# A change to a kernel

A Trainium2 kernel in raw Bass. Each change is traced through the code before it is run; then its result is given, and at the end why.

## The inputs

From the reference program:

~~~python
D_MODEL = 1024
BATCH = 1
SEQ = 512
DEPTH = 1
POOL_WINDOWS = (2, 4, 8, 16)
POOL_GROUPS = len(POOL_WINDOWS)
POOL_WIDTH = D_MODEL // 2
POOL_GW = POOL_WIDTH // POOL_GROUPS
N_HEADS = 16
HEAD_DIM = 64
N_KV_GROUPS = 2
HPG = N_HEADS // N_KV_GROUPS
NSA_WIDTH = N_HEADS * HEAD_DIM
KV_WIDTH = N_KV_GROUPS * HEAD_DIM
CMP_LEN = 32
CMP_STRIDE = 16
CMP_HIDDEN = 256
SEL_BLOCK = 64
N_SEL = 16
WINDOW = 512
Q_BLOCK = 64
SEL_BONUS = 1e4
NEG_INF = -1e30
ROPE_THETA = 10000.0
D_FF = 4 * D_MODEL
RMS_EPS = 1e-6
IN_SIZES = (POOL_WIDTH, NSA_WIDTH, KV_WIDTH, KV_WIDTH, KV_WIDTH, KV_WIDTH, KV_WIDTH, KV_WIDTH, 3 * N_HEADS, 2 * D_MODEL)
N_IN = sum(IN_SIZES)
IN_SPLITS = tuple(int(v) for v in np.cumsum(IN_SIZES)[:-1])
N_FOX_HEADS = 8
N_SB_HEADS = 8
FOX_WIDTH = N_FOX_HEADS * HEAD_DIM
SB_WIDTH = N_SB_HEADS * HEAD_DIM
N_GROUPS = 4
EXPERTS_PER_GROUP = 4
N_EXPERTS = N_GROUPS * EXPERTS_PER_GROUP
TOP_K_EXPERTS = 2
D_FF_EXPERT = D_MODEL // 2
Q_BLOCK_2 = 128
N_MOD = 6
def setup_inputs(seed=0):
    out = dict(first_inputs(seed))
    for name, value in second_inputs(seed + 1).items():
        if name != "x":
            out[name + "_2"] = value
    return out
def setup_inputs(seed=0):
    import zlib
    import numpy as np
    out = dict(_drawn_inputs(seed))
    spreads = {}
    factors = {'pe_k': 8.0,
     'pe_v': 2.815,
     'ada_b_2': 3.143,
     'norm1_g_2': 8.0,
     'b_forget_2': 8.0,
     'norm2_g_2': 4.841,
     'router_group_b_2': 64.0,
     'router_expert_b_2': 8.0,
     'final_g_2': 7.649}
    for name, (base, spread) in spreads.items():
        noise = np.random.default_rng([zlib.crc32(name.encode()), seed]).standard_normal(out[name].shape)
        drawn = base * np.exp(spread * noise) if base else spread * noise
        out[name] = jnp.asarray(drawn.astype(out[name].dtype))
    for name, factor in factors.items():
        out[name] = (out[name] * factor).astype(out[name].dtype)
    return out
~~~

## The kernel

This version passes the check below. Parts that the changes do not touch are left out, as marked.

~~~python
from contextlib import ExitStack
import numpy as np
import concourse.bass as bass
from concourse import mybir
F32 = mybir.dt.float32
F32R = mybir.dt.float32r
BF16 = mybir.dt.bfloat16
I32 = mybir.dt.int32
U32 = mybir.dt.uint32
ALU = mybir.AluOpType
ACT = mybir.ActivationFunctionType
AX = mybir.AxisListType.X
S = 512
D = 1024
NEG = -1e30
EPS = 1e-6
NRAW = 5
NSPL = 4
# ... lines 19 to 21 left out
OFF = (0, 128, 384, 768)
# ... lines 23 to 29 left out
VG_MIX, VG_MLP, VG_FIN, V_PS, VG1, VG2, V_C, V_BF = 0, 8, 16, 24, 28, 36, 44, 52
# ... lines 31 to 33 left out
    def up(self, *keys):
        self.n += self.step
        for k in keys:
            self.at[k] = self.n
        return self.sem, self.step
# ... lines 39 to 55 left out
class Psum:
# ... lines 57 to 60 left out
        self.ring, self.last = {}, [None] * 8
    def take(self, key, banks):
        self.ring[banks] = self.ring.get(banks, 0) + 1
        i = banks[self.ring[banks] % len(banks)]
        self.bank[key], self.prev[key] = i, self.last[i]
        self.last[i] = key
        return self.aps[i]
    def __getitem__(self, key):
        return self.aps[self.bank[key]]
def flat(a):
    return a.rearrange("p a b -> p (a b)")
def hif(ap):
    return ap.bitcast(F32)
def make_plan(t):
    plan = []
    def whole(name, kind="split"):
        plan.extend((name, u, kind) for u in range(t[name].shape[0]))
# ... lines 78 to 92 left out
    ada = 0
# ... lines 94 to 106 left out
    moe0 = len(plan)
# ... lines 108 to 119 left out
def build_program(nc, t, ctx):
    def sb(name, shape, dt=F32):
        return ctx.enter_context(nc.sbuf_tensor(name, shape, dt))
    def mark(name, step=1):
        m = Mark(ctx.enter_context(nc.semaphore(name)), step)
        marks.append(m)
        return m
# ... lines 127 to 131 left out
    M = sb("M", [128, 8, S])
    PB = sb("PB", [128, 2, 1280])
    TB = sb("TB", [128, 3, 1280])
    PC = sb("PC", [128, 4, S])
    TAB = sb("TAB", [128, 2, S])
    VV = sb("VV", [128, 2, S])
    TMP = sb("TMP", [128, 4, S])
    identf = sb("identf", [128, 128])
    rotT = sb("rotT", [128, 128])
    onesf = sb("onesf", [128, 128])
# ... lines 142 to 149 left out
    vecs = sb("vecs", [128, 64])
    modt = sb("modt", [128, 48])
    gsc = sb("gsc", [128, 32])
    small = sb("small", [128, 64])
# ... lines 154 to 156 left out
    VBK = sb("VBK", [128, 4, 128])
    stat = sb("stat", [128, 3, 4, 4])
# ... lines 159 to 164 left out
    ps = Psum([ctx.enter_context(nc.psum_tensor(f"ps{i}", [128, 512], F32))[:, :] for i in range(8)])
    P = mark("pe_done")
    HI = mark("act_weights_hi")
    A = mark("act_done")
    LOV = mark("dve_weights_lo")
    V = mark("dve_done")
    LOP = mark("pool_weights_lo")
    G = mark("pool_done")
# ... lines 173 to 179 stand in the diff
    YS = [mark(f"unit_rows_stored{i}", 16) for i in range(2)]
    XE = [mark(f"extra_rows_landed{i}", 16) for i in range(2)]
    YE = [mark(f"extra_rows_stored{i}", 16) for i in range(2)]
    GAT = [mark(f"token_rows_landed{i}", 16) for i in range(4)]
    OUT = mark("out_stored", 16)
    EXTRA = mark("extra_units_over")
    plan, moe0, always = make_plan(t)
    IDX = {(name, u): n for n, (name, u, _) in enumerate(plan)}
# ... lines 188 to 200 stand in the diff
            spl[n], lo_by[n] = k % NSPL, "dve" if k in (0, 2) else "pool"
            if n >= moe0:
                lo_by[n] = "dve"
            spl_prev[n], sheld[k % NSPL] = sheld.get(k % NSPL), n
    LOADS, SPLITS = [[] for _ in plan], [[] for _ in plan]
# ... lines 206 to 216 stand in the diff
    def lo(n):
        return LOV(n) if lo_by[n] == "dve" else LOP(n)
    def freed(key):
        return A(("ev", key)) if ("ev", key) in A.at else V(("ev", key))
    def hi_half(act, n):
        act.wait_ge(*LANDED[slot[n]](n))
        if spl_prev[n] is not None:
            act.wait_ge(*P(("fed", spl_prev[n])))
        act.activation(RS[:, spl[n], 0, :], raws[slot[n]], ACT.Copy).then_inc(*HI.up(n))
    def lo_half(eng, n, mark):
        s = spl[n]
        eng.wait_ge(*HI(n))
        eng.tensor_tensor(RS[:, s, 1, :], raws[slot[n]], hif(RS[:, s, 0, :]), ALU.subtract).then_inc(*mark.up(n))
# ... lines 230 to 245 left out
    PN = [[PB[:, 0, :], PB[:, 1, :]], [TB[:, 2, :], flat(M[:, 4:7, :])[:, 0:1280]]]
    F2 = PB[:, 0, 0:1024].rearrange("p (g n) -> p g n", g=2)
    FP = (PB[:, 1, 0:992], TB[:, 0, 0:992])
    CW2 = TB[:, 2, 0:384].rearrange("p (c n) -> p c n", c=2)
    CTB = TB[:, 2, 384:508]
    MCB = TB[:, 2, 508:636]
    HIDS = [TB[:, 1, 0:256], TB[:, 1, 640:896]]
    HT = TB[:, 1, 256:512].rearrange("p (c n) -> p c n", c=2)
    T0, T1 = TB[:, 1, 512:574], TB[:, 1, 576:638]
    SCQ = [PB[:, 0, 0:512], PB[:, 0, 512:1024]]
    SCW = [PB[:, 1, 0:512], PB[:, 1, 512:1024]]
    gts = GTS.rearrange("p (i h b) -> p i h b", i=4, b=3)
    mcb = MCB.rearrange("p (i n) -> p i n", i=4)
    UU, UA, UB, UC = PB[:, 0, 0:512], PB[:, 0, 512:1024], PB[:, 1, 0:512], PB[:, 1, 512:1024]
# ... lines 260 to 266 stand in the diff
    VA = [VV[:, 0, :], VV[:, 1, :], TAB[:, 0, :], TAB[:, 1, :]]
    FB = [TMP[:, 0, :], TMP[:, 1, :]]
    ABT = TMP[:, :, :].rearrange("p a n -> p (a n)")[:, 0:1280]
    RW, RK, IO = flat(VBK[:, :, :])[:, 0:160], flat(KCZ[:, :, :])[:, 0:64], flat(VBK[:, :, :])[:, 160:288]
    G2, GF, G2B = flat(TAB[:, :, :]), flat(VV[:, :, :]), flat(TMP[:, 2:4, :])
# ... lines 272 to 274 left out
    HROWS = [PB[:, 0, 0:1024], PB[:, 1, 0:1024], TB[:, 0, 0:1024], TB[:, 1, 0:1024]]
    XIN, YOUT = [PB[:, 0, 0:1024], PB[:, 1, 0:1024]], [TB[:, 0, 0:1024], TB[:, 1, 0:1024]]
# ... lines 277 to 283 left out
    RB = (0, 1, 2, 3, 4, 5, 6)
# ... lines 285 to 293 left out
    def extra_units(eng, own, body):
# ... lines 295 to 297 left out
        before = [m.n for m in own]
# ... lines 299 to 307 left out
    def tensor(pe):
        ps.restart()
        def take(key, banks=ALL8):
            b = ps.take(key, banks)
            if ps.prev[key] is not None:
                pe.wait_ge(*freed(ps.prev[key]))
            return b
# ... lines 315 to 367 left out
        def spread(key, j, banks=ALL8):
            b = take(key, banks)
            pe.wait_ge(*V(("dg", key)))
            pe.matmul(b[:, :], onesf[:, :], TMP[:, j, :], start=True, stop=True).then_inc(*P.up(key))
# ... lines 372 to 395 left out
        def compress_in():
            for kv in range(2):
                b = take(("ch", kv), B67)
                pe.wait_ge(*V(("cmp", kv)))
                for c in range(4):
                    n = IDX["w_c", kv * 4 + c]
                    pe.wait_ge(*LANDED[slot[n]](n))
# ... lines 403 to 448 left out
        for i, u in enumerate(QKV):
            dense("w_qkv", u, RH, 0, 8, (lambda k: V(("h", k))) if i == 0 else None, RB6)
            if i == 1:
                pe.wait_ge(*LD["onesf"](0))
# ... lines 453 to 455 left out
                pe.wait_ge(*LD["identf"](0))
# ... lines 457 to 516 left out
        def nsa_scores(s):
# ... lines 518 to 522 left out
            for i in (3, 2, 0, 1):
                x, o = NBK[i]
                w = 128 * (i + 1)
                for a in range(2):
                    b = ps["ns", s, a, x] if o else take(("ns", s, a, x), (0, 1, 2, 3, 4, 5, 6))
                    h = slice(64 * a, 64 * a + 64)
                    pe.matmul(b[:, o:o + w], X[h, pr, 128 * i:128 * i + 128], Kd[h, br, pr // 4, 0:w], start=True,
# ... lines 530 to 535 stand in the diff
                    b = ps["ntp", s, a, x] if o else take(("ntp", s, a, x), (0, 1, 2, 3, 4, 5, 6))
                    for ii in range(j, 4):
                        c = OFF[ii] + 128 * j
                        last = pe.transpose(b[:, o + 128 * (ii - j):o + 128 * (ii - j) + 128],
                                            PN[s % 2][a][:, c:c + 128], identf[:, :])
                    if j != 1:
                        last.then_inc(*P.up(("ntp", s, a, x)))
        def nsa_values(s):
            pr, br = s // 2, s % 2
            if br == 0:
                b = take(("o", pr), (7,))
# ... lines 547 to 549 left out
                pe.matmul(b[:, :], VBK[:, 2 * (pr // 4) + pr % 2, :], PC[:, pr // 2, :], start=True, stop=False,
                          skip_group_check=True)
# ... lines 552 to 554 left out
            for j in range(4):
                x, _ = TPX[j]
                for a in range(2):
                    if j < 3:
                        pe.wait_ge(*freed(("ntp", s, a, x)))
                    last = pe.matmul(b[64 * a:64 * a + 64, 128 * j:512],
                                     VV[:, br, 128 * j + 64 * (pr // 4):128 * j + 64 * (pr // 4) + 64],
                                     TB[:, a, PACK[j]:PACK[j] + 512 - 128 * j], start=False, stop=False,
                                     skip_group_check=True)
# ... lines 564 to 571 left out
        def second_u(u):
            b = take(("yp", u))
            pe.wait_ge(*V(("uc", u)))
            pe.matmul(b[:, :], WP[:, 128 * u:128 * u + 128], UC, start=True, stop=True).then_inc(*P.up(("yp", u)))
        for m in range(8):
            if m >= 4:
                dense("w_u", m - 4, RH, 0, 8)
                if m == 4:
                    pe.wait_ge(*LD["wp"](0))
# ... lines 581 to 586 left out
        second_u(3)
        for m in range(8):
            dense("w_ga", m, RH, 0, 8)
            if m % 2 == 1:
# ... lines 591 to 608 stand in the diff
                if f == m == 0:
# ... lines 610 to 617 stand in the diff
        pe.wait_ge(*V(("sq3", 7)))
        row_sums(("rms", 3), RST)
        pe.wait_ge(*V(("sq4", 7)))
        row_sums(("rms", 4), SQ2)
# ... lines 622 to 653 left out
        def sb_suffix(m):
            SPt = PB[:, m % 2, :]
            pe.wait_ge(*G(("mk", m)))
            for j in (0, 1, 3, 2):
# ... lines 658 to 660 left out
                pe.matmul(b[:, o:o + w], ntri[:, :], SPt[:, PACK[j]:PACK[j] + w], start=False, stop=False,
                          skip_group_check=True)
# ... lines 663 to 665 left out
                last = pe.matmul(b[:, o:o + 128], identb[:, :], maskt[:, :], start=False, stop=True,
                                 skip_group_check=True)
                if j != 1:
                    last.then_inc(*P.up(("su", m, x)))
        def sb_values(n):
            b = take(("so", n // 2), (6, 7))
            for j in range(4):
                for m in (n - 3, n - 2):
# ... lines 674 to 678 left out
                    last = pe.matmul(b[r0:r0 + 64, 128 * j:512], VA[j][:, 64 * m:64 * m + 64],
                                     TB[:, m % 3, PACK[j]:PACK[j] + 512 - 128 * j], start=(j == 0), stop=False,
                                     skip_group_check=True)
# ... lines 682 to 706 left out
        pe.wait_ge(*LD["rw"](0))
# ... lines 708 to 725 left out
        for ii in range(4):
            last = pe.matmul(b[:, 64:80], onesb[:, :], MB[:, 16 * ii:16 * ii + 16], start=False, stop=(ii == 3),
                             skip_group_check=True)
# ... lines 729 to 746 left out
        def up(u, name, bi):
            d = XH[u % 2]
            b = take((name, u), (bi,))
            for c in range(4):
                n = IDX[name, (u, c)]
                s = spl[n]
                pe.wait_ge(*HI(n))
                for kk in range(2):
                    k = 2 * c + kk
                    if k in (0, 4) and name == "w_gate":
                        pe.wait_ge(*V(("xh", u, k // 4)))
                    xh, xlo = (d[:, x, k // 4, 128 * (k % 4):128 * (k % 4) + 128] for x in (0, 1))
                    wh, wl = (RS[:, s, x, 512 * kk:512 * kk + 512] for x in (0, 1))
                    pe.matmul(b[:, :], xh, wh, start=(k == 0), stop=False)
                    pe.matmul(b[:, :], xlo, wh, start=False, stop=False)
                    if kk == 0:
                        pe.wait_ge(*lo(n))
                    last = pe.matmul(b[:, :], xh, wl, start=False, stop=(k == 7))
                last.then_inc(*P.up(("fed", n), (name, u)))
# ... lines 766 to 805 left out
    def scalar(act):
        def evict(key, out, func=ACT.Copy, rows=slice(0, 128), cols=slice(0, 512), also=(), **kw):
            act.wait_ge(*P(key))
            act.activation(out, ps[key][rows, cols], func, **kw).then_inc(*A.up(("ev", key), *also))
        def square(tag, k, out, **kw):
            act.activation(out, X[:, k, :], ACT.Square, **kw).then_inc(*A.up((tag, k)))
        def root(key, col, src=None):
            act.wait_ge(*P(key))
            act.activation(NR[:, col:col + 4], ps[key][:, 0:4], ACT.Sqrt, bias=small[:, 0:1], scale=1.0 / D).then_inc(
                *A.up(("ev", key)))
        act.dma_start(vecs[:, :], t["vecs"]).then_inc(*LD["vecs"].up(0))
        act.wait_ge(*LD["vecs"](0))
        for k in range(8):
            if k % 2 == 0:
                act.wait_ge(*XL[k // 2](0))
            act.activation(RH[:, 0, k, :], X[:, k, :], ACT.Copy, scale=GM_VECS(VG_MIX, k)).then_inc(*A.up(("h", k)))
# ... lines 822 to 872 left out
        def attend(tag, N, added, first, done):
            for n in range(N + 3):
                if n % 2 == 0 and n >= 4:
                    done(n - 3)
                if n < N:
                    for i in (3, 2, 1, 0):
                        w = 128 * (i + 1)
                        pd = PB[:, n % 2, OFF[i]:OFF[i] + w]
# ... lines 881 to 889 left out
                        if added:
                            act.activation(pd, pd, ACT.Exp, bias=mx, scale=-1.0, accum_out=sm).then_inc(
                                *A.up((tag + "ex", n, i)))
                        else:
                            act.activation(pd, ps[key][:, 0:w], ACT.Exp, bias=mx, accum_out=sm).then_inc(
                                *A.up((tag + "ex", n, i), ("ev", key)))
                if 1 <= n <= N:
# ... lines 897 to 899 left out
                    for bi, c, w, js in ((4, 0, 512, (0,)), (5, 512, 512, (1, 3)), (6, 1024, 256, (2,))):
                        key = (tag + "tp", m, bi)
                        act.wait_ge(*P(key))
                        act.activation(TB[:, m % 3, c:c + w], ps.aps[bi][:, 0:w], ACT.Copy).then_inc(
                            *A.up(("ev", key), *[(tag + "T", m, j) for j in js]))
        for n in range(18):
            for a in range(2 if n < 16 else 0):
                for i in (3, 2, 0, 1):
                    pd = PN[n % 2][a][:, OFF[i]:OFF[i] + 128 * (i + 1)]
# ... lines 909 to 916 stand in the diff
                act.activation(RA[:, 0, k, :], ps["o", k], ACT.Copy).then_inc(*A.up(("oh", k)))
        act.wait_ge(*P(("nsc", 15, 1, 1)))
        for i in range(4):
            act.dma_start(X[:, 2 * i:2 * i + 2, :], t["xT"][:, 2 * i:2 * i + 2, :]).then_inc(*XL[i].up(1))
        act.wait_ge(*P(("npv", 15)))
        act.dma_start(WP, t["w_pool"]).then_inc(*LD["wp"].up(0))
        act.dma_start(ICT, t["ict"]).then_inc(*LD["ict"].up(0))
# ... lines 924 to 926 left out
        def scaled_y(u):
            evict(("yp", u), PC[:, u, :], scale=GM_VECS(V_PS, u))
# ... lines 929 to 940 left out
        for u in range(4):
            act.wait_ge(*A(("ev", ("yp", u))))
            act.activation(RA[:, 0, u, :], PC[:, u, :], ACT.Copy).then_inc(*A.up(("yh", u)))
        def merged_hi(k, tag):
            act.wait_ge(*G((tag + "sum", k)))
            act.activation(RH[:, 0, k, :], M[:, k, :], ACT.Copy).then_inc(*A.up((tag, k)))
# ... lines 947 to 957 left out
        for m in range(8):
# ... lines 959 to 969 left out
            act.activation(RA[:, 0, m, :], X[:, m, :], ACT.Copy, scale=GM_VECS(VG_MLP, m)).then_inc(*A.up(("ha", m)))
        act.dma_start(ADB, t["adab"]).then_inc(*LD["adab"].up(0))
        act.activation(CA, vecs[:, V_C:V_C + 8], ACT.Sigmoid).then_inc(*A.up("ca"))
        for f in range(4):
            for m in range(8):
                splits_act(act, IDX["w_ff1", 8 * f + m])
                if f == m == 0:
                    root(("rms", 2), 0)
                    evict(("rmsb", 2), RST)
# ... lines 979 to 984 left out
                act.activation(TMP[:, i, :], ps["w_ff1", 8 * f + m], ACT.Relu).then_inc(*A.up(("relu", 8 * f + m)))
                act.wait_ge(*V(("ff", 8 * f + m)))
                if m == 0:
                    act.wait_ge(*P(("fed", IDX["w_ff2", 8 * f - 1] if f else IDX["w_out", 7])))
# ... lines 989 to 998 stand in the diff
                    act.wait_ge(*V(("ev", ("w_ff2", 24 + m))))
                    if m == 0:
                        act.wait_ge(*V(("ff", 31)))
                        square("sq3a", 0, RST)
                        square("sq4a", 0, SQ2, scale=GM_VECS(VG_FIN, 0))
                    else:
# ... lines 1005 to 1008 left out
                        square("sq4a", m, TMP[:, m % 2, :], scale=GM_VECS(VG_FIN, m))
# ... lines 1010 to 1013 left out
        act.activation(NR[:, 4:8], NR[:, 4:8], ACT.Sqrt, bias=small[:, 0:1], scale=1.0 / D).then_inc(*A.up("n2r"))
        for k in range(8):
            act.wait_ge(*V(("h2w", k)))
            act.activation(RH[:, 0, k, :], TMP[:, k % 4, :], ACT.Identity, bias=modt[:, k:k + 1]).then_inc(
                *A.up(("h2", k)))
        def fin_z(name, u, scale, free):
            act.wait_ge(*P((name, u)))
            if free is not None:
                act.wait_ge(*free)
# ... lines 1023 to 1029 stand in the diff
        splits_act(act, IDX["w2_fa", 0])
        act.wait_ge(*V(("h2", 7)))
        evict(("w2_fa", 0), TMP[0:8, 0, :], ACT.Identity, slice(0, 8), bias=vecs[0:8, V_BF:V_BF + 1], also=["fy"])
        act.wait_ge(*A("fy"))
        act.activation(TMP[0:8, 1, :], TMP[0:8, 0, :], ACT.Abs).then_inc(*A.up("fabs"))
        act.wait_ge(*A("fabs"))
        act.activation(TMP[0:8, 1, :], TMP[0:8, 1, :], ACT.Exp, scale=-1.0).then_inc(*A.up("fexp"))
        act.wait_ge(*A("fexp"))
        act.activation(TMP[0:8, 1, :], TMP[0:8, 1, :], ACT.Ln, bias=small[0:8, 1:2]).then_inc(*A.up("fln"))
        act.wait_ge(*V("fscan"))
        act.dma_start(t["nf"], TMP[0:8, 3, :]).then_inc(*LD["nf"].up(0))
# ... lines 1041 to 1045 left out
        def fox_done(m):
            if m % 2 == 1:
                act.wait_ge(*P(("fpv", m)))
                act.activation(RA[:, 0, m // 2, :], ps["fo", m // 2], ACT.Copy).then_inc(*A.up(("oh2", m // 2)))
# ... lines 1050 to 1057 left out
        def sb_logs(n):
# ... lines 1059 to 1066 left out
            act.activation(ABT, ABT, ACT.Exp, scale=-1.0).then_inc(*A.up(("absexp", n)))
            act.wait_ge(*A(("absexp", n)))
            act.activation(ABT, ABT, ACT.Ln, bias=small[:, 1:2]).then_inc(*A.up(("absln", n)))
        def sb_weights(m):
            if m >= 3:
                act.wait_ge(*P(("sbv", m - 3)))
            for x in (0, 1, 2):
# ... lines 1074 to 1076 left out
                act.activation(TB[:, m % 3, o:o + w], ps["z", m, x][:, 0:w], ACT.Exp).then_inc(
# ... lines 1078 to 1081 left out
        for n in range(10):
# ... lines 1083 to 1086 left out
            if n >= 3 and n % 2 == 1:
                k = n // 2
                act.wait_ge(*P(("so", k)))
                act.activation(RA[:, 0, 3 + k, :], ps["so", k], ACT.Copy).then_inc(*A.up(("sh", k)))
# ... lines 1091 to 1113 left out
        act.dma_start(RW, t["rw"]).then_inc(*LD["rw"].up(0))
        act.dma_start(RK, t["rk"]).then_inc(*LD["rk"].up(0))
        act.dma_start(IO, t["io"]).then_inc(*LD["io"].up(0))
        for k in (6, 7):
            merged_hi(k, "mg2")
        one_row = lambda a: a.rearrange("(o n) -> o n", o=1).broadcast_to([128, 1024])
        for m in range(8):
# ... lines 1121 to 1124 left out
            else:
                if m >= 3:
                    act.wait_ge(*G(("sq5", m - 2)))
                elif m == 1:
                    act.wait_ge(*G(("mg2sum", 7)))
# ... lines 1130 to 1136 stand in the diff
        for k in range(8):
            act.wait_ge(*V(("htw", k)))
            act.activation(M[:, k, :], M[:, k, :], ACT.Identity, bias=modt[:, 24 + k:25 + k]).then_inc(*A.up(("ht", k)))
        evict("logits", TMP[0:20, 0, :], ACT.Identity, slice(0, 20), bias=vecs[0:20, V_BF + 1:V_BF + 2])
        for i in range(4):
            evict(("hr", i, 1), HROWS[i][:, 512:1024])
# ... lines 1143 to 1153 left out
        def prep(u):
            for hf in range(2):
# ... lines 1156 to 1158 left out
                act.activation(XH[u % 2][:, 0, hf, :], ps["xt", u, hf], ACT.Copy).then_inc(*A.up(("xh", u, hf)))
# ... lines 1160 to 1165 left out
        def experts(u0, u1):
# ... lines 1167 to 1173 left out
            for u in range(u0, u1):
# ... lines 1175 to 1189 left out
                act.activation(AH[u % 2][:, 0, :], ps["at", u], ACT.Copy).then_inc(*A.up(("ah", u)))
# ... lines 1191 to 1194 left out
        act.activation(small[:, 24:25], small[:, 1:2], ACT.Sqrt).then_inc(*A.up("root0"))
        def normed(i):
            act.wait_ge(*V(("q3", i)))
            act.activation(OB[i][0], OB[i][0], ACT.Copy, scale=small[:, 16 + i:17 + i]).then_inc(*A.up(("q4", i)))
        for i in range(4):
            act.wait_ge(*V(("y2", i)))
            act.activation(OB[i][1], OB[i][0], ACT.Square, accum_out=small[:, 16 + i:17 + i]).then_inc(*A.up(("q1", i)))
            act.wait_ge(*A(("q1", i)))
            act.activation(small[:, 16 + i:17 + i], small[:, 16 + i:17 + i], ACT.Sqrt, bias=small[:, 0:1],
                           scale=1.0 / D).then_inc(*A.up(("fin", i)))
            if i in (1, 2):
                normed(i - 1)
    def vector(dve):
        def tt(out, a, b, op, *keys):
            dve.tensor_tensor(out, a, b, op).then_inc(*V.up(*keys))
        def after(*keys):
            for k in keys:
                dve.wait_ge(*V(k))
# ... lines 1213 to 1219 left out
        dve.memset(small[:, 0:1], EPS).then_inc(*V.up("eps"))
        dve.memset(small[:, 1:2], 1.0).then_inc(*V.up("const"))
# ... lines 1222 to 1228 left out
        dve.memset(VBK[:, :, :], 0.0).then_inc(*V.up("vbk0"))
# ... lines 1230 to 1255 left out
        def blocks(u):
# ... lines 1257 to 1270 left out
            for lp in range(16):
                o = FP[kv][:, lp * 62:lp * 62 + 62].rearrange("p (g n) -> p g n", g=2)
                dve.tensor_scalar(o, F2[:, :, 2 * lp:2 * lp + 481:16], PE2[:, kv * 16 + lp:kv * 16 + lp + 1], None,
                                  ALU.add).then_inc(*V.up(("cmp", kv)))
# ... lines 1275 to 1383 left out
        def attend(tag, N, added, weight, done):
            for n in range(N + 3):
# ... lines 1386 to 1412 left out
                for i in range(4):
                    w = 128 * (i + 1)
                    pd = PB[:, n % 2, OFF[i]:OFF[i] + w]
# ... lines 1416 to 1419 left out
        def nsa_shift(n):
# ... lines 1421 to 1425 left out
            for i in (3, 2, 0, 1):
                x, o = NBK[i]
                w = 128 * (i + 1)
                for a in range(2):
                    dve.wait_ge(*P(("nsc", n, a, 0 if i == 2 else i)))
                    dve.tensor_tensor_reduce(out=PN[n % 2][a][:, OFF[i]:OFF[i] + w], in0=ps["ns", n, a, x][:, o:o + w],
                                             in1=MZ[:, 512 - w:512], scale=-1.0, scalar=3e38, op0=ALU.add, op1=ALU.min,
                                             accum_out=stat[:, 0, 2 * (n % 2) + a, i:i + 1]).then_inc(
# ... lines 1434 to 1441 left out
        def nsa_out(n, a, x):
            key = ("ntp", n, a, x)
            dve.wait_ge(*P(key))
            dve.tensor_copy(TB[:, a, 512 * x:512 * x + 512], ps[key]).then_inc(*V.up(("ev", key)))
# ... lines 1446 to 1479 left out
        def pooled(u):
            w = (2, 4, 8, 16)[u]
            dve.wait_ge(*P(("w_u", u)))
            if u:
                dve.wait_ge(*P(("yp", u - 1)))
# ... lines 1485 to 1493 left out
            if u == 0:
                dve.wait_ge(*LD["ict"](0))
# ... lines 1496 to 1549 left out
        def ada_unit(u):
# ... lines 1551 to 1554 left out
            J, k, half = u // 16, (u % 16) // 2, u % 2
            acc = ACC[2 * J + half]
            dve.wait_ge(*LANDED[slot[n]](n))
            if k == 0:
                dve.tensor_scalar(acc, raws[slot[n]], CA[:, 0:1], None, ALU.mult).then_inc(*V.up(("ada", u)))
                return
            after(("ada", u - 2))
            dve.scalar_tensor_tensor(acc, raws[slot[n]], CA[:, k:k + 1], acc, ALU.mult, ALU.add).then_inc(
                *V.up(("ada", u)))
        for f in range(4):
            for m in range(8):
# ... lines 1566 to 1577 left out
                tt(TMP[:, 2 + i, :], TMP[:, i, :], ps["w_ff1", x], ALU.mult, ("ev", ("w_ff1", x)))
                after(("ev", ("w_ff1", x)))
                tt(TMP[:, 2 + i, :], TMP[:, 2 + i, :], RST, ALU.mult, ("ff", x))
                if i == 0:
# ... lines 1582 to 1602 stand in the diff
                if f == 3 and m == 7:
                    last_square("sq3", G(("sq3", 6)))
                if f == 3 and m:
                    dve.wait_ge(*A(("sq4a", m)))
                    if m > 1:
                        after(("sq4", m - 1))
                    tt(SQ2, SQ2, TMP[:, m % 2, :], ALU.add, ("sq4", m))
# ... lines 1610 to 1654 left out
        dve.tensor_tensor_scan(TMP[0:8, 3, :], TMP[0:8, 2, :], TMP[0:8, 0, :], 0.0, ALU.add, ALU.add).then_inc(
# ... lines 1656 to 1665 left out
                dve.tensor_copy(VA[i], ps[name, i]).then_inc(*V.up(("ev", (name, i))))
# ... lines 1667 to 1675 left out
        def sb_softplus(n):
# ... lines 1677 to 1679 left out
            for x, o, w in SEGS:
                dve.scalar_tensor_tensor(PB[:, n % 2, o:o + w], ps["z", n, x][:, 0:w], 0.0, ABT[:, o:o + w], ALU.max,
                                         ALU.add).then_inc(*V.up(("sps", n)))
# ... lines 1683 to 1705 left out
        for m in range(8):
            splits_dve(dve, IDX["w2_out", m])
            dve.wait_ge(*P(("w2_out", m)))
            dve.scalar_tensor_tensor(X[:, m, :], ps["w2_out", m], modt[:, 16 + m:17 + m], X[:, m, :], ALU.mult,
                                     ALU.add).then_inc(*V.up(("ev", ("w2_out", m))))
            if m == 7:
                last_square("sq5", G(("sq5", 6)))
        dve.wait_ge(*LD["g2r"](0))
        dve.wait_ge(*LD["g2b"](0))
# ... lines 1715 to 1793 left out
        dve.tensor_tensor_scan(xi, xe, xa, 0.0, ALU.add, ALU.add).then_inc(*chain())
# ... lines 1795 to 1807 left out
        dve.wait_ge(*LD["io"](0))
# ... lines 1809 to 1883 left out
        dve.wait_ge(*LD["gfb"](0))
        for i in range(4):
            A_, B_ = OB[i]
            dve.wait_ge(*GAT[i](1))
            for hf in range(2):
                h = slice(512 * hf, 512 * hf + 512)
                dve.wait_ge(*P(("xr", i, hf)))
                dve.scalar_tensor_tensor(A_[:, h], A_[:, h], WK[:, 0, i:i + 1], ps["xr", i, hf], ALU.mult,
                                         ALU.add).then_inc(*V.up(("y1", i)))
            after(("y1", i))
            dve.scalar_tensor_tensor(A_, B_, WK[:, 1, i:i + 1], A_, ALU.mult, ALU.add).then_inc(*V.up(("y2", i)))
# ... lines 1895 to 1897 left out
    def gpsimd(pool):
        def tt(out, a, b, op, *keys):
            pool.tensor_tensor(out, a, b, op).then_inc(*G.up(*keys))
# ... lines 1901 to 1906 left out
        def fin(u):
            v = pend[0]
            if v is not None and v < 8:
# ... lines 1910 to 1914 left out
                tt(TMP[:, 2 + v % 2, :], TMP[:, v % 2, :], TAB[:, 0, :], ALU.mult, ("ropec", v))
# ... lines 1916 to 1921 left out
            if i == 6:
                for c in range(8):
                    splits_pool(pool, IDX["w_c", c])
        fin(None)
# ... lines 1926 to 1932 stand in the diff
        def merged_sum(name, gate, m, tag):
            pool.wait_ge(*V((tag + "b", m)))
            tt(M[:, m, :], M[:, m, :], TMP[:, m % 4, :], ALU.add, (tag + "sum", m))
        def merged_lo(k, tag):
# ... lines 1937 to 2040 left out
        pool.wait_ge(*LD["gfb"](0))
# ... lines 2042 to 2044 left out
    def sync(sp):
        def late(n):
            name, (u, c), _ = plan[n]
            j = u - 16
            if j not in unit_of:
                unit_of[j] = sp.value_load(EXI[0:1, j:j + 1], min_val=0, max_val=15)
            return t[name][bass.ds(unit_of[j], 1), c, :, :].rearrange("a p n -> (a p) n")
# ... lines 2052 to 2058 stand in the diff
                    sp.wait_ge(*P(("hr", 3, 1)))
                else:
                    sp.wait_ge(*A(("sh", 4)))
                    sp.wait_ge(*V(("ev", ("so", 4))))
            elif before is not None and plan[before][0] == "ada":
                sp.wait_ge(*V(("ada", plan[before][1])))
            elif before is not None and plan[before][2] == "raw":
                sp.wait_ge(*P(("fed", before)))
            elif before is not None:
                sp.wait_ge(*lo(before))
# ... lines 2069 to 2074 left out
            sp.dma_start(raws[r], src).then_inc(*LANDED[r].up(n))
# ... lines 2076 to 2079 left out
        def const(name, dst):
            sp.dma_start(dst, t[name]).then_inc(*LD[name].up(0))
        unit_of = {}
        for i in range(4):
            sp.dma_start(X[:, 2 * i:2 * i + 2, :], t["xT"][:, 2 * i:2 * i + 2, :]).then_inc(*XL[i].up(0))
# ... lines 2085 to 2097 left out
        for n in range(first_ff, first_sb):
            loads(plan[n][:2])
            if plan[n][0] == "w_ff1" and zeroed < 2 * NUNIT - 16:
                if zeroed == 0:
                    sp.wait_ge(*V("zeros"))
                u = zeroed
                dst = t["xs"][128 * u:128 * u + 128, :] if u < NUNIT else t["ys"][128 * (u - 7):128 * (u - 7) + 128, :]
                sp.dma_start(dst, ZEROS).then_inc(*ZERO.up("all"))
                zeroed += 1
        def forget_row(n):
            if n >= 2:
                sp.wait_ge(*V(("fmx", n - 2, 0)))
            sp.dma_start(FB[n % 2], t["nf"][n:n + 1, :].broadcast_to([128, 512])).then_inc(*LD[f"fb{n % 2}"].up(n))
        sp.wait_ge(*LD["nf"](0))
# ... lines 2112 to 2117 left out
        def extra():
            for n in range(always, len(plan)):
                loads(plan[n][:2])
            for i in range(2):
                sp.wait_ge(*XE[i](max(u for u in range(16, NUNIT) if u % 2 == i)))
                sp.wait_ge(*YE[i](max(u for u in range(16, NUNIT) if u % 2 == i)))
            for m in LANDED:
                sp.wait_ge(m.sem, m.n)
        extra_units(sp, [], extra)
        sp.nop().then_inc(*EXTRA.up(0))
        for i in range(4):
            if i < 2:
                sp.wait_ge(*G(("q5", i)))
                sp.dma_start(t["out"][0, 128 * i:128 * i + 128, :], OB[i][1]).then_inc(*OUT.up("all"))
                continue
            for hf in range(2):
                h = slice(512 * hf, 512 * hf + 512)
                sp.wait_ge(*V(("o", i, hf)))
                sp.dma_start(t["out"][0, 128 * i:128 * i + 128, h], OB[i][1][:, h]).then_inc(*OUT.up("all"))
        sp.wait_ge(*OUT("all"))
# ... lines 2138 to 2160 left out
def cols(v, n):
    return np.asarray(v).reshape(n, 128).T
def constants():
# ... lines 2164 to 2190 left out
    c["ctb"] = np.concatenate([np.tile(co, (2, 2)), np.tile(si, (2, 2))], axis=1)
# ... lines 2192 to 2194 left out
    c["ict"] = np.tile(np.concatenate([1.0 / np.minimum(np.arange(16) + 1, w) for w in (2, 4, 8, 16)]).astype(f), (128, 1))
    rk = np.zeros((128, 64), f)
    rk[:, 0:16] = np.tile(np.array([4, 3, 2, 1], f), 4)
# ... lines 2198 to 2200 left out
    c["io"] = np.tile(np.arange(128, dtype=f), (128, 1))
    return c
def layout(i):
# ... lines 2204 to 2242 left out
    rw = np.concatenate([np.asarray(i["router_group_w_2"])[0], np.asarray(i["router_expert_w_2"])[0]], axis=1)
# ... lines 2244 to 2251 left out
def build(nc, arrays):
    t = {}
    for name, a in arrays.items():
        t[name] = nc.dram_tensor(f"in_{name}", a.shape, mybir.dt.from_np(a.dtype), kind="ExternalInput").ap()
# ... lines 2256 to 2262 stand in the diff
    import concourse.bacc as bacc
    from concourse.bass_utils import run_bass_kernel_spmd
    nc = bacc.Bacc("TRN2", target_bir_lowering=False, num_devices=1)
    arrays = layout(inputs)
# ... lines 2267 to 2269 left out
~~~

## The check

Each version is built for the chip and then run in the instruction-level simulator with its race detector on. The run must end, and the outputs must be finite and agree with the reference within bounds. A version can fail by a data race, a semaphore race, a deadlock, NaN or inf, wrong values, a read of memory that it has not written, or a refusal by the build. The simulator fills memory that was never written with NaN and refuses most reads of bytes that still belong to an earlier tile.

## Change 1, to the kernel above

~~~diff
--- before.py
+++ after.py
@@ -173,7 +173,7 @@
     XL = [mark(f"x_landed{i}", 16) for i in range(4)]
     LD = {n: mark(f"landed_{n}", 16) for n in (
         "vecs", "onesf", "identf", "rotT", "tab", "ntri", "nones", "sltm", "maskb", "maskz", "maskt", "pe2", "mcb", "cw2",
-        "ctb", "wp", "ict", "mod", "adab", "nf", "fb0", "fb1", "rw", "rk", "io", "g2r", "g2b", "gfb")}
+        "ctb", "wp", "ict", "mod", "modt", "adab", "nf", "fb0", "fb1", "rw", "rk", "io", "g2r", "g2b", "gfb")}
     ZERO = mark("slots_zeroed", 16)
     SCAT = mark("rows_scattered", 16)
     XS = [mark(f"unit_rows_landed{i}", 16) for i in range(2)]
@@ -188,13 +188,17 @@
     raws = [RAW[:, i, :] for i in range(NRAW)] + [RAW2[:, i, :] for i in range(8)]
     raws += [flat(M[:, 2 * j:2 * j + 2, :]) for j in range(4)] + [flat(PC[:, 2:4, :]), TB[:, 2, 0:1024]]
     NWIDE = NRAW + 14
-    wide = [NWIDE - 1, NWIDE - 2] + list(range(NRAW, NRAW + 8)) + [(moe0 + i) % NRAW for i in range(NRAW)]
+    raws += [PB[:, 0, 0:1024], PB[:, 1, 0:1024], TB[:, 0, 0:1024], TB[:, 1, 0:1024]]
+    NADA = len(raws) - NWIDE
+    before = [sum(p[0] != "ada" for p in plan[:n]) for n in range(moe0 + 1)]
+    wide = [NWIDE - 1, NWIDE - 2] + list(range(NRAW, NRAW + 8)) + [(before[moe0] + i) % NRAW for i in range(NRAW)]
     wide += list(range(NRAW + 8, NWIDE - 2))
-    LANDED = [mark(f"raw_landed{i}", 16) for i in range(NWIDE)]
+    LANDED = [mark(f"raw_landed{i}", 16) for i in range(len(raws))]
     slot, raw_prev, held = {}, {}, {}
     spl, spl_prev, sheld, lo_by = {}, {}, {}, {}
     for n, (name, u, kind) in enumerate(plan):
-        r = slot[n] = n % NRAW if n < moe0 else wide[(n - moe0) % NWIDE]
+        r = wide[(n - moe0) % NWIDE] if n >= moe0 else NWIDE + u % NADA if name == "ada" else before[n] % NRAW
+        slot[n] = r
         raw_prev[n], held[r] = held.get(r), n
         if kind == "split":
             k = len(spl)
@@ -206,11 +210,18 @@
     nl, nsp = 2, 2
     for n in range(len(plan)):
         end = always if n < always else len(plan)
-        ahead = n + 4 if n < moe0 - 5 else n + 14 if n < moe0 else n + NWIDE - 1
+        if n < moe0 - 5:
+            ahead, kinds = n, [0, 0]
+            while ahead + 1 < moe0 and kinds[plan[ahead + 1][0] == "ada"] < (NRAW - 1, NADA - 1)[
+                    plan[ahead + 1][0] == "ada"]:
+                ahead += 1
+                kinds[plan[ahead][0] == "ada"] += 1
+        else:
+            ahead = n + 14 if n < moe0 else n + NWIDE - 1
         while nl <= min(ahead, end - 1):
             LOADS[n].append(nl)
             nl += 1
-        while nsp <= min(n + NSPL - 1, end - 1):
+        while nsp < end and sum(plan[i][2] == "split" for i in range(n + 1, nsp + 1)) < NSPL:
             if plan[nsp][2] == "split":
                 SPLITS[n].append(nsp)
             nsp += 1
@@ -260,7 +271,8 @@
     WP, ICT = TB[:, 0, 0:512], TB[:, 1, 0:64]
     CA = small[:, 8:16]
     ACC = [flat(M[:, 2 * j:2 * j + 2, :]) for j in range(4)] + [flat(PC[:, 2 * j:2 * j + 2, :]) for j in range(2)]
-    G2ROW = PC[:, 0, :]
+    MROW = [TAB[:, 0, :], TAB[:, 1, :], VV[:, 0, :]]
+    MT = flat(VBK[:, :, :])[0:48, 0:128]
     ZEROS = TB[:, 2, 0:1024]
     ADB = RT[:, 512:560]
     QA = KB = PC
@@ -530,6 +542,7 @@
                               stop=True).then_inc(*P.up(("nsc", s, a, i)))
         def nsa_turn(s):
             for a in range(2):
+                pe.wait_ge(*A(("npt", s, a)))
                 pe.wait_ge(*G(("npt", s, a)))
                 for j in (0, 1, 3, 2):
                     x, o = TPX[j]
@@ -591,18 +604,14 @@
                 dense("w_pp", m // 2, RA, 0, 4, (lambda k: V(("ya", k))) if m == 1 else None)
         for m in range(8):
             dense("w_out", m, RH, 0, 8, (lambda k: V(("mg", k)) if k % 2 == 0 else G(("mg", k))) if m == 0 else None)
-        def modulation():
-            b = take("modt", (7,))
-            pe.wait_ge(*V(("ada", 47)))
-            for j in range(40):
-                last = pe.matmul(b[:, j:j + 1], ACC[j // 8][:, 128 * (j % 8):128 * (j % 8) + 128], onesf[:, 0:1],
-                                 start=True, stop=True)
-            last.then_inc(*P.up("modt"))
-            b = take("g2row", (7,))
-            for c in range(2):
-                last = pe.matmul(b[32 * c:32 * c + 1, :], onesf[:, 0:1], ACC[5][:, 512 * c:512 * c + 512], start=True,
-                                 stop=True, skip_group_check=True)
-            last.then_inc(*P.up("g2row"))
+        def modulation(J):
+            b = take(("ada", J), (7,))
+            pe.wait_ge(*V(("ada", 16 * J + 15)))
+            for c in range(4):
+                last = pe.matmul(b[32 * c:32 * c + 1, :], onesf[:, 0:1],
+                                 ACC[2 * J + c // 2][:, 512 * (c % 2):512 * (c % 2) + 512], start=True, stop=True,
+                                 skip_group_check=True)
+            last.then_inc(*P.up(("ada", J)))
         for f in range(4):
             for m in range(8):
                 dense("w_ff1", 8 * f + m, RA, 0, 8, (lambda k: V(("ha", k))) if f == m == 0 else None, RB)
@@ -610,8 +619,12 @@
                     pe.wait_ge(*V(("sq2", 7)))
                     row_sums(("rms", 2), RST, RB)
                     spread(("rmsb", 2), 3, RB)
-                if f == 3 and m == 1:
-                    modulation()
+                if f and m == 1:
+                    modulation(f - 1)
+            if f == 3:
+                b = take("modt", RB)
+                pe.wait_ge(*LD["modt"](0))
+                pe.transpose(b[:, 0:48], MT, identf[0:48, 0:48]).then_inc(*P.up("modt"))
             for m in range(8):
                 dense("w_ff2", 8 * f + m, RH, 0, 8,
                       (lambda k: V(("ft", 8 * f + k)) if k % 2 == 0 else G(("ft", 8 * f + k))) if m == 0 else None, RB)
@@ -909,8 +922,14 @@
                     mx, sm = (stat[:, x, 2 * (n % 2) + a, i:i + 1] for x in (0, 1))
                     act.wait_ge(*V(("nmx", n, a, i)))
                     act.activation(pd, pd, ACT.Exp, bias=mx, scale=-1.0, accum_out=sm).then_inc(*A.up(("nex", n, a, i)))
-            for a in range(2 if 1 <= n <= 16 else 0):
-                evict(("ntp", n - 1, a, 2), TB[:, a, 1024:1280], cols=slice(0, 256))
+            for a in range(2):
+                if n < 16:
+                    act.wait_ge(*V(("nwt", n, a)))
+                    pd = PN[n % 2][a][:, OFF[3]:OFF[3] + 512]
+                    act.activation(pd, pd, ACT.Copy, scale=stat[:, 2, 2 * (n % 2) + a, 3:4]).then_inc(
+                        *A.up(("npt", n, a)))
+                if 1 <= n <= 16:
+                    evict(("ntp", n - 1, a, 2), TB[:, a, 1024:1280], cols=slice(0, 256))
             if n >= 3 and n % 2 == 1:
                 k = n // 2 - 1
                 act.wait_ge(*P(("npv", n - 2)))
@@ -989,10 +1008,15 @@
                 act.activation(RH[:, 0, m, :], TMP[:, 2 + i, :], ACT.Copy).then_inc(*A.up(("fh", 8 * f + m)))
                 if 16 * f + m < 48:
                     splits_act(act, IDX["ada", 16 * f + m])
-            if f == 3:
-                for c in range(2):
-                    act.wait_ge(*V(("g2row", c)))
-                    act.dma_start(t["mod"][c:c + 1, :], G2ROW[32 * c:32 * c + 1, :]).then_inc(*LD["mod"].up(c))
+                if f and m == 3:
+                    for c in range(4):
+                        act.wait_ge(*V(("mrow", f - 1, c)))
+                        act.dma_start(t["mod"][4 * f - 4 + c:4 * f - 3 + c, :], MROW[f - 1][32 * c:32 * c + 1, :]).then_inc(
+                            *LD["mod"].up((f - 1, c)))
+                if f == 3 and m == 6:
+                    act.wait_ge(*LD["mod"]((2, 3)))
+                    act.dma_start(MT, t["mod"].rearrange("a b -> (a b)").rearrange("(m p) -> m p", p=128)).then_inc(
+                        *LD["modt"].up(0))
             for m in range(8):
                 splits_act(act, IDX["w_ff2", 8 * f + m])
                 if f == 3:
@@ -1023,7 +1047,6 @@
             act.activation(M[0:64, 2 * u, :], ps[name, u][0:64, :], ACT.Copy, scale=scale).then_inc(*A.up((name, u)))
             act.activation(M[64:128, 2 * u + 1, :], ps[name, u][64:128, :], ACT.Copy, scale=scale).then_inc(
                 *A.up(("ev", (name, u))))
-        act.wait_ge(*LD["mod"](1))
         for u in range(4):
             splits_act(act, IDX["w2_qa", u])
             evict(("w2_qa", u), QA[:, u, :], scale=0.125)
@@ -1130,7 +1153,7 @@
                 square("sq5a", m, TMP[:, m % 2, :])
             if m == 2:
                 act.wait_ge(*P(("so", 4)))
-                act.dma_start(G2, one_row(t["mod"].rearrange("a b -> (a b)"))).then_inc(*LD["g2r"].up(0))
+                act.dma_start(G2, one_row(t["mod"][10:12, :].rearrange("a b -> (a b)"))).then_inc(*LD["g2r"].up(0))
                 act.dma_start(G2B, one_row(t["g2b"])).then_inc(*LD["g2b"].up(0))
                 act.dma_start(GF, one_row(t["final_g"])).then_inc(*LD["gfb"].up(0))
         root(("rms", 5), 0)
@@ -1582,21 +1605,23 @@
                     dve.wait_ge(*A(("fh", x)))
                     tt(RH[:, 1, m, :], TMP[:, 2, :], hif(RH[:, 0, m, :]), ALU.subtract, ("ft", x))
                 ada_unit(16 * f + m)
-                if x == 25:
-                    dve.wait_ge(*LD["adab"](0))
-                    dve.wait_ge(*P("modt"))
-                    tt(modt[:, 0:40], ps["modt"][:, 0:40], ADB[:, 0:40], ALU.add, ("ev", "modt"))
-                    after(("ev", "modt"))
-                    dve.scalar_tensor_tensor(gsc[:, 0:8], modt[:, 8:16], small[:, 1:2], vecs[:, VG1:VG1 + 8], ALU.add,
-                                             ALU.mult).then_inc(*V.up("g1s"))
-                    dve.scalar_tensor_tensor(gsc[:, 8:16], modt[:, 32:40], small[:, 1:2], vecs[:, VG2:VG2 + 8], ALU.add,
-                                             ALU.mult).then_inc(*V.up("g2s"))
-                    after("g1s")
-                    tt(gsc[:, 16:24], gsc[:, 0:8], vecs[:, VG_FIN:VG_FIN + 8], ALU.mult, "ggs")
-                    dve.wait_ge(*P("g2row"))
-                    for c in range(2):
-                        dve.tensor_copy(G2ROW[32 * c:32 * c + 1, :], ps["g2row"][32 * c:32 * c + 1, :]).then_inc(
-                            *V.up(("g2row", c), ("ev", "g2row")))
+                if f and m == 2:
+                    dve.wait_ge(*P(("ada", f - 1)))
+                    for c in range(4):
+                        r = slice(32 * c, 32 * c + 1)
+                        dve.tensor_copy(MROW[f - 1][r, :], ps["ada", f - 1][r, :]).then_inc(
+                            *V.up(("mrow", f - 1, c), ("ev", ("ada", f - 1))))
+            if f == 3:
+                dve.wait_ge(*LD["adab"](0))
+                dve.wait_ge(*P("modt"))
+                tt(modt[:, :], ps["modt"][:, 0:48], ADB, ALU.add, ("ev", "modt"))
+                after(("ev", "modt"))
+                dve.scalar_tensor_tensor(gsc[:, 0:8], modt[:, 8:16], small[:, 1:2], vecs[:, VG1:VG1 + 8], ALU.add,
+                                         ALU.mult).then_inc(*V.up("g1s"))
+                dve.scalar_tensor_tensor(gsc[:, 8:16], modt[:, 32:40], small[:, 1:2], vecs[:, VG2:VG2 + 8], ALU.add,
+                                         ALU.mult).then_inc(*V.up("g2s"))
+                after("g1s")
+                tt(gsc[:, 16:24], gsc[:, 0:8], vecs[:, VG_FIN:VG_FIN + 8], ALU.mult, "ggs")
             for m in range(8):
                 splits_dve(dve, IDX["w_ff2", 8 * f + m])
                 residual("w_ff2", 8 * f + m, m)
@@ -1926,7 +1951,7 @@
         for n in range(16):
             for a in range(2):
                 pool.wait_ge(*V(("nwt", n, a)))
-                for i in (3, 2, 0, 1):
+                for i in (2, 0, 1):
                     pd = PN[n % 2][a][:, OFF[i]:OFF[i] + 128 * (i + 1)]
                     pool.tensor_scalar(pd, pd, stat[:, 2, 2 * (n % 2) + a, i:i + 1], None, ALU.mult).then_inc(
                         *G.up(("npt", n, a)))
@@ -2052,7 +2077,9 @@
         def load(n):
             name, u, _ = plan[n]
             r, before = slot[n], raw_prev[n]
-            if before is None and r >= NRAW:
+            if before is None and r >= NWIDE:
+                sp.wait_ge(*P(("yp", 3)))
+            elif before is None and r >= NRAW:
                 if r < NRAW + 8:
                     sp.wait_ge(*P(("w2_sb", 7)))
                 elif r < NRAW + 12:
@@ -2256,7 +2283,7 @@
     t["out"] = nc.dram_tensor("out_0", (1, S, D), F32, kind="ExternalOutput").ap()
     t["xs"] = nc.dram_tensor("xs", (NUNIT * 128, D), F32, kind="Internal").ap()
     t["ys"] = nc.dram_tensor("ys", (NUNIT * 128, D), F32, kind="Internal").ap()
-    t["mod"] = nc.dram_tensor("mod", (2, 512), F32, kind="Internal").ap()
+    t["mod"] = nc.dram_tensor("mod", (12, 512), F32, kind="Internal").ap()
     t["nf"] = nc.dram_tensor("nf", (8, 512), F32, kind="Internal").ap()
     program(nc, t)
 def kernel(**inputs):
~~~

### Trace

1. The hunks, in the diff's order.
- Marks: `LD` gains "modt".
- Slots: four raws are added, `PB[:, 0/1, 0:1024]` and `TB[:, 0/1, 0:1024]`, as 19 to 22. `NADA` = 4. `before[n]` counts non-ada units. `LANDED` grows to 23.
- Lookahead: `LOADS` counts ada and other units apart. `SPLITS` now counts split units only.
- Buffers: `G2ROW` goes. `MROW` (TAB 0, TAB 1, VV 0) and `MT` (VBK, 48 x 128) come.
- PE: `nsa_turn` also waits for `A(("npt", s, a))`. `modulation(J)` writes four rows of bank 7. A transpose gives "modt" in an RB bank.
- ACT: it scales the i = 3 block of `PN`, stores twelve rows of `mod`, reloads them to `MT`, and drops one wait. `G2` reads rows 10 and 11.
- DVE: it copies `MROW`, and the modt arithmetic moves behind the f = 3 ff1 loop.
- Pool: block 3 is dropped.
- SP: the first ada loads wait for `P(("yp", 3))`.
- DRAM: `mod` becomes (12, 512).

2. Slot arithmetic. NWIDE = 5 + 14 = 19, and the raws before the addition number 5 + 8 + 4 + 2 = 19, so the new ones are 19 to 22. `wide` has 2 + 8 + 5 + 4 = 19 entries. Its RAW part starts at `before[moe0] % 5`, which continues the non-ada rotation. Indices close.

3. Do the ada slots overwrite live data? `WP` lies in TB 0, `UC` in PB 1, `ICT` in TB 1. The last visible reader is `yp 3`, and its completion is what SP awaits. `UC` depends on the pooled work before it, and `ZEROS` is TB 2, outside these slots. Reuse waits for `V(("ada", u - 4))` through `raw_prev`. Closed for the printed users.

4. Modulation layout. Row 4J + c holds `ACC[2J + c//2]` at 512(c % 2), flat offset 2048J + 512c. Flat / 128 gives the 48 columns of modt, and `MT` row m transposed is column m. Rows 10 and 11 are ACC[5], as `G2` needs. The transpose takes [48, 128] with a 48 x 48 identity and gives [128, 48]. Correct.

5. Is the one-row write at partition 96 legal? Column tiles start at 0, 32, 64 or 96. The Trainium skill's "PSUM — Partial Sum Buffer" states that `first_mm` clears only the quadrants written, so four starts in one bank do not disturb each other. Nothing accumulates here either. DVE copies keep the same start partition on both sides.

6. Order of the mod chain. At f = 3: PE issues ada 2 at m = 1, DVE copies at m = 2, ACT stores at m = 3 and waits at m = 6 for `LD["mod"]((2, 3))`. That value is 12 x 16 = 192, the full count of all issued stores, so no partial completion can meet it. The reload, then PE's wait for `LD["modt"]`, then DVE's `P("modt")` follow. None of them needs a later ff2 step. The removed `LD["mod"](1)` guarded PC row 0 as a DMA source, and PC is no longer one. PE's read of ACC[5] precedes the 192 that ACT has met. Closed.

7. The npt split. ACT reads `stat[:, 2, ...]` after `V(("nwt", n, a))` and writes `OFF[3]` = 768 to 1280. Pool takes 0 to 768, so they are disjoint. PE waits for both. ACT now waits for nwt(n) before it evicts ntp(n-1, a, 2). Could DVE need that bank first? Only if it shifts n+1 before weighting n. The DVE loop is left out, so this stays open.

8. Loads. In a run of (w_ff1, ada) pairs, load ada u waits for ada u-4, which depends only on units already loaded. Closed for ff. SP's non-ada lookahead stays four units, slot reuse five units.

9. The `SPLITS` rule counts over every non-split unit, not just ada. Which others are non-split? SP has a separate branch `plan[before][2] == "raw"` with `P(("fed", before))` beside the ada branch. PE's `compress_in` waits for `LANDED[slot[n]](n)` of `w_c` directly rather than for HI. So the eight w_c units are raw. Pool runs `splits_pool` for w_c at `i == 6`, which puts them after QKV[6].

10. Numbers, counting from QKV[0] as 0: QKV[4] = 4, QKV[5] = 5, QKV[6] = 6, w_c 0..7 = 7..14, QKV[7] = 15.
- Old rule at n = 4: nsp up to 7, so nothing beyond w_c 0.
- New rule at n = 4: the sum over 5..nsp is 2 for nsp = 7..14 and 3 at 15, still below 4. Therefore `SPLITS[4]` contains 15.
- At n = 5 it adds QKV[8] = 16, at n = 6 QKV[9] = 17.

The old rule first split 15 at n = 12, inside the w_c units.

11. What does the split of 15 wait for? `hi_half` does `act.wait_ge(*LANDED[slot[n]](n))`. Five slots rotate, so raw_prev of 15 is 10 = w_c 3. SP waits for `P(("fed", 10))` before that load. So ACT, at QKV[4], waits until PE has run the first half of `compress_in`, which belongs to the place after QKV[6]. The old rule never split further ahead than the raw slots allow. The new one reaches 11 units ahead with five slots.

12. Can PE reach `compress_in` without ACT? Dense 5 and 6 have their halves from earlier splits, and six banks suffice. But `splits_act` stands before the evict in every printed ACT loop, so ACT's work at QKV[4] would be held behind the split. If QKV[4] is a compress input, `V(("cmp", kv))` needs its eviction. If it is a query, key or value unit, the rotation with `rotT` or the transpose with `identf` is PE work on its evicted result, likely queued behind dense 5 or 6, before `compress_in`. If PE needs ACT's work behind the split, there is a cycle: ACT waits for a landing, SP for fed w_c 3, PE for ACT. The QKV loop bodies are left out, so the lag of that PE work is not shown. The cycle is avoided only if all of it follows `compress_in`.

13. Pool shares the exposure. Unit 16 has k = 8, which gives it to Pool at QKV[5]. Its raw_prev is w_c 4, which needs `V(("cmp", 1))` from DVE. Unit 15 has k = 7 and goes to Pool at QKV[4], ahead of the rope work there.

14. Weighing. The modulation path, ada slots and npt scaling close on the printed lines, apart from the open DVE order of step 7. The first and strongest fault is the split lookahead leaping the eight raw w_c units while their slots are not yet fed. It is met early, in the first QKV phase, on every schedule if the hidden PE work has its natural place. The forecast is a hang. A pass would rest on `compress_in` needing nothing of ACT from QKV[4] on.

Verdict before the run: it deadlocks (chance of passing: 36 in 100).

### Result

The version deadlocked.

~~~text
DeadlockException: Deadlock detected!
simulate(): machine quiescent with 16 timeline(s) still parked — deadlock:
  Core 0: PE waits for ACT, ACT waits for SP, SP waits for PE.
  The program has branches, so an instruction said to be still to come may never run.
  Core 0: PE is stuck at I-1540 (Matmult, kernel.py:373): act_done (Sem102) is 18 and must be >= 19. ACT I-10922 (Activation, kernel.py:843) would add 1, but comes 3 instructions after I-10919, where ACT is stuck; 665 more instructions would add to it.
  Core 0: ACT is stuck at I-10919 (EventSemaphore, just before kernel.py:236): raw_landed0 (Sem156) is 48 and must be >= 64. SP I-96 (DMACopy, kernel.py:2102) would add 16, but comes 3 instructions after I-90, where 
~~~

## Trying a fix

Step 11 already found this fault: ACT, parked before line 236, wants `raw_landed0` at 64, slot 0's fourth load, which fits unit 15 there. SP waits for PE, and PE waits at `act_done` 18 for ACT's 19. The split window must count raw `w_c` units and omit only ada units. SP's line is cut.

~~~diff
--- before.py
+++ after.py
@@ -222,5 +222,5 @@
             LOADS[n].append(nl)
             nl += 1
-        while nsp < end and sum(plan[i][2] == "split" for i in range(n + 1, nsp + 1)) < NSPL:
+        while nsp < end and sum(plan[i][0] != "ada" for i in range(n + 1, nsp + 1)) < NSPL:
             if plan[nsp][2] == "split":
                 SPLITS[n].append(nsp)
~~~

Before the ada units the window is again three units ahead, so unit 15 is split at 12 and its load needs only unit 10. Among the ada units it still reaches three other units ahead, within the five rotating slots and the four split slots. The risk is a fault the early hang hid: the DVE order of step 7, or a left-out user of the `PB`, `TB`, `TAB`, `VV` or `VBK` rows. That leaves a pass likely, not sure. Chance of passing: 77 in 100.

The patched version passed the check.

The run confirms that the hang is gone and that no fault behind it stops the check; the patched version was not run on a chip. The patch cures the fault and keeps ada units outside the count. It gives up only the longer split reach across `w_c` and any other raw unit that is not ada. In the cause, "must count raw `w_c` units" is too strong: the need is that no engine waits at a split for a load that itself waits for work behind that split, and counting them is one way.

## Why change 1 failed

The rule comes from the code: a split may stand at a place in an engine's order only if the load that it waits for can land without anything that the engine issues after that wait. Outside the ada units, with five rotating slots, a load waits for the use of the unit five before it. Before the change, `n + NSPL - 1` reached three units ahead, raw ones included, so the slot was freed by a unit before the one at hand. The waits are real semaphore waits in the program, so a chip would hang too (not run).

The trace in hindsight. The forecast of a deadlock was right, and steps 9 to 11 decided it. Steps 9, 10 and 12 rested on left-out plan and QKV lines. The message settles step 12's doubt: PE does need an ACT result that sits behind the split wait. Step 12 names too late a wait for SP: SP was parked three instructions before the load, not yet at the wait for w_c 3 just in front of it. By the slot arithmetic the first load that needs `compress_in` is that of unit 12, which waits for w_c 0. In step 8, "stays four units" is too high for the run of pairs that it takes: the limit of three ada units stops the lookahead of a `w_ff1` unit at three others, which still covers the split window. It says nothing of the Pool exposure in step 13, which the patched window covers as well, since unit 16 is now split at 13. Step 7's open order of weighting and shifting is settled for the simulator, since the patched version keeps that ACT sequence and passes. The modulation and ada-slot changes of steps 3 to 6 passed with it, though no run tested them alone.

To carry over. When a lookahead is changed to count only one kind of unit, recount it across the longest run of the other kind, and check that no engine is told to wait for a load whose slot is freed only by work that needs what that engine issues after the wait.
